# A change to a kernel

A Trainium2 kernel in raw Bass. Each change is traced through the code before it is run; then its result is given, and at the end why.

## The inputs

From the reference program:

~~~python
D_MODEL = 1024
BATCH = 1
SEQ = 512
DEPTH = 1
DEC_BATCH = 8
DEC_SEQ = 1
PAST_LEN = 4096
PAGE_SIZE = 128
PLE_DIM = 256
A_WIDTH = D_MODEL
A_GROUPS = 8
A_GROUP_DIM = A_WIDTH // A_GROUPS
A_CHUNK = 128
GLA_HEADS = 4
GLA_DK = D_MODEL // 2 // GLA_HEADS
GLA_DV = D_MODEL // GLA_HEADS
GLA_RANK = 16
GLA_TAU = 16.0
GLA_CHUNK = 16
PEER_HEADS = 8
PEER_NKEYS = 128
PEER_N = PEER_NKEYS * PEER_NKEYS
PEER_DKEY = 256
PEER_TOPK = 16
PEER_BLOCK = 128
DEEPNORM_ALPHA = (2.0 * DEPTH) ** 0.25
DEEPNORM_BETA = (8.0 * DEPTH) ** -0.25
LN_EPS = 1e-5
IN_SIZES = (A_WIDTH, A_WIDTH, GLA_HEADS * GLA_DK, GLA_HEADS * GLA_DK, GLA_HEADS * GLA_DV, GLA_HEADS * GLA_DV, GLA_RANK, D_MODEL, D_MODEL)
IN_COLS = sum(IN_SIZES)
kernel_name = 'hybrid_gmlp_gla_peer_decoder_step'
_drawn_inputs = setup_inputs
def setup_inputs(seed: int = 0) -> dict:
    key = jax.random.key(seed)
    ks = jax.random.split(key, 32)
    def nrm(k, shape, scale):
        return jax.random.normal(k, shape, jnp.float32) * scale
    return {
        'x_prompt': nrm(ks[0], (BATCH, SEQ, D_MODEL), 1.0),
        'x_sample': nrm(ks[1], (DEC_BATCH, DEC_SEQ, D_MODEL), 1.0),
        'state_gla': nrm(ks[2], (DEPTH, DEC_BATCH, GLA_HEADS, GLA_DK, GLA_DV), 0.5),
        'p_prompt': nrm(ks[3], (DEPTH, BATCH, SEQ, PLE_DIM), 1.0),
        'p_sample': nrm(ks[4], (DEPTH, DEC_BATCH, DEC_SEQ, PLE_DIM), 1.0),
        'w_in': nrm(ks[5], (DEPTH, D_MODEL, IN_COLS), D_MODEL ** -0.5),
        'w_s': nrm(ks[6], (DEPTH, A_GROUPS, A_CHUNK, A_CHUNK), A_CHUNK ** -0.5),
        'b_s': 1.0 + nrm(ks[7], (DEPTH, A_GROUPS, A_CHUNK), 0.1),
        'ln_v_g': 1.0 + nrm(ks[8], (DEPTH, A_WIDTH), 0.05),
        'ln_v_b': nrm(ks[9], (DEPTH, A_WIDTH), 0.02),
        'w_gk': nrm(ks[10], (DEPTH, GLA_RANK, GLA_HEADS * GLA_DK), GLA_RANK ** -0.5),
        'b_gk': nrm(ks[11], (DEPTH, GLA_HEADS * GLA_DK), 0.1),
        'gla_norm_g': 1.0 + nrm(ks[12], (DEPTH, GLA_DV), 0.05),
        'w_br_a': nrm(ks[13], (DEPTH, A_WIDTH, D_MODEL), A_WIDTH ** -0.5),
        'w_br_b': nrm(ks[14], (DEPTH, GLA_HEADS * GLA_DV, D_MODEL), (GLA_HEADS * GLA_DV) ** -0.5),
        'w_o': nrm(ks[15], (DEPTH, D_MODEL, D_MODEL), DEEPNORM_BETA * D_MODEL ** -0.5),
        'ln1_g': 1.0 + nrm(ks[16], (DEPTH, D_MODEL), 0.05),
        'ln1_b': nrm(ks[17], (DEPTH, D_MODEL), 0.02),
        'peer_wq': nrm(ks[18], (DEPTH, D_MODEL, PEER_HEADS * PEER_DKEY), D_MODEL ** -0.5),
        'peer_keys': nrm(ks[19], (DEPTH, PEER_HEADS, 2, PEER_NKEYS, PEER_DKEY // 2), (PEER_DKEY // 2) ** -0.5),
        'peer_u': nrm(ks[20], (DEPTH, PEER_N, D_MODEL), D_MODEL ** -0.5),
        'peer_v': nrm(ks[21], (DEPTH, PEER_N, D_MODEL), DEEPNORM_BETA),
        'ln2_g': 1.0 + nrm(ks[22], (DEPTH, D_MODEL), 0.05),
        'ln2_b': nrm(ks[23], (DEPTH, D_MODEL), 0.02),
        'w_pe': nrm(ks[24], (DEPTH, PLE_DIM, D_MODEL), PLE_DIM ** -0.5),
        'w_pg': nrm(ks[25], (DEPTH, D_MODEL, D_MODEL), D_MODEL ** -0.5),
    }
def setup_inputs(seed=0):
    import zlib
    import numpy as np
    out = dict(_drawn_inputs(seed))
    spreads = {}
    factors = {'ln_v_b': 2.857, 'ln2_b': 3.224}
    for name, (base, spread) in spreads.items():
        noise = np.random.default_rng([zlib.crc32(name.encode()), seed]).standard_normal(out[name].shape)
        drawn = base * np.exp(spread * noise) if base else spread * noise
        out[name] = __import__('jax').numpy.asarray(drawn.astype(out[name].dtype))
    for name, factor in factors.items():
        out[name] = (out[name] * factor).astype(out[name].dtype)
    return out
~~~

## The kernel

This version passes the check below. Parts that the changes do not touch are left out, as marked.

~~~python
import math
from contextlib import ExitStack
import concourse.bass as bass
from concourse import mybir
F32 = mybir.dt.float32
U32 = mybir.dt.uint32
ALU = mybir.AluOpType
ACT = mybir.ActivationFunctionType
AX = mybir.AxisListType
D = 1024
T, S = 512, 8
N = T + S
NT = T // 128
KC = D // 128
G = 8
H, DK, DV, RANK = 4, 128, 256, 16
PH, NK, TOPK = 8, 128, 16
SLOTS = PH * TOPK
EPS = 1e-5
ALPHA = 2.0 ** 0.25
TAU = 16.0
NEG = -3.0e38
BC = 256
BLOCKS = [f"{name}{i}" for name, width in (("q", H * DK), ("k", H * DK), ("v", D), ("va", D), ("ua", D), ("r", D),
                                           ("ga", D), ("gb", D), ("bra", D), ("brb", D)) for i in range(width // BC)]
TILES = ((0, 1), (2, 3, NT))
NG = (256, 256 + S)
CW = 256 + S
RING = 3
ROUTE_PARTS = 7
AHEAD = 4
ITERS = NT * PH
UB, VB = 6, 10
LATE, END = 15, ITERS - 1
X2_OF_FIRST = 2 * PH
PAIR = 2 * TOPK
SAMPLE_ROUTES_AT = 21
SAMPLE_DOTS_AT, SAMPLE_SUMS_AT = 26, 28
REST_AT = {0: 18, 1: 20, 2: 27, NT: 30}
def group(j):
    return 0 if j < 2 else 1
def rows(j):
    return 128 if j < NT else S
def cols(j):
    return slice(128 * j, 128 * j + rows(j))
def local(j):
    return slice(128 * (j % 2), 128 * (j % 2) + 128) if j < NT else slice(256, CW)
def columns(g, name):
    return [("job", g, name, i, c) for i in range(2 if name in ("q", "k") else 4) for c in range(2)]
def natural(g, name, i):
    return [("job", g, name, i, j) for j in TILES[g]]
def weave(a, b):
    out, done = [], 0
    for i, e in enumerate(a):
        out.append(e)
        upto = (i + 1) * len(b) // len(a)
        out += b[done:upto]
        done = upto
    return out
def mixers(g):
    j0, j1 = TILES[g][:2]
    q = columns(g, "q")
    out = [("job", g, "low", 0)] + q[:2] + [("job", g, "decay", h) for h in range(H)] + [("soft", g)] + q[2:]
    out += [("scan", g)] + columns(g, "k")
# ... lines 65 to 90 left out
def out_rows(g):
    return [("job", g, "wo", i, j) for i in range(4) for j in TILES[g]]
def queries(g):
    return [("job", g, "wq", i, j) for i in range(PH) for j in TILES[g]]
def cost(e):
    if e[0] == "job":
        return {"low": 1.5, "decay": 1.0, "wo": 3.8, "wq": 3.8, "att": 1.2, "o": 1.6, "kv": 1.0, "ot": 1.0, "z": 2.0,
                "outer": 1.4, "os": 3.2, "sk": 1.0, "t1": 1.0, "t2": 1.0}.get(e[2], 3.6)
    return 1.0
def spread_over(events, first, last):
    table, total, run = {}, sum(cost(e) for e in events), 0.0
    start = first[0] * TOPK + first[1]
    n = last[0] * TOPK + last[1] - start + 1
    for e in events:
        at = start + min(int(run / total * n), n - 1)
        table.setdefault(divmod(at, TOPK), []).append(e)
        run += cost(e)
    return table
def turn(g, name, j):
    return [("job", g, name, half, j) for half in range(2)]
def rest(j):
    return turn(1, "t2", j) + [("job", 1, w, s, j) for s in range(4) for w in ("pg", "pe")]
def choice(j, h):
    parts = [("route", j, h, part) for part in range(ROUTE_PARTS)]
    return parts[:2] + [("q turn", j, h), ("scores", j, h)] + parts[2:]
def choices_at():
    table = {}
    def put(events, step, slots):
        for e, k in zip(events, slots):
            table.setdefault(divmod(TOPK * step + k, TOPK), []).append(e)
    for r in range(1, ITERS):
        if r == 1:
            put(choice(0, 1), -1, (1, 2, 2, 3, 4, 5, 6, 7, 8))
        elif r - 3 in range(SAMPLE_ROUTES_AT - 1, SAMPLE_ROUTES_AT + 2):
            put(choice(*divmod(r, PH)), r - 3, (8, 9, 10, 11, 12, 13, 14, 15, 15))
        elif r == 2 * PH:
            put(choice(*divmod(r, PH)), r - 3, (7, 9, 10, 11, 13, 15, 16, 18, 20))
        else:
            put(choice(*divmod(r, PH)), r - 3, (5, 7, 8, 10, 12, 14, 16, 18, 20))
    for half in range(2):
        put(choice(NT, half), SAMPLE_ROUTES_AT + half, (0, 1, 2, 3, 4, 5, 6, 7, 7))
    put([("samples",)], SAMPLE_ROUTES_AT + 1, (7,))
    return table
def plan():
    x1 = [[("x1", j, part) for part in range(2)] for j in range(NT + 1)]
    wo, wq = out_rows(0), queries(0)
    out = mixers(0) + wo[:7] + x1[0][:1] + wo[7:] + x1[0][1:] + turn(0, "t1", 0) + wq[:1]
    out += choice(0, 0)
    out += x1[1] + turn(0, "t1", 1) + wq[1:2]
    second = out_rows(1) + [e for j in TILES[1] for e in x1[j]]
    second += [e for j in TILES[1] for e in turn(1, "t1", j)]
    wq2 = queries(1)
    behind = spread_over(wq[2:] + mixers(1) + second + wq2[:1], (-1, 0), (13, 6))
    behind.update(spread_over(wq2[1:], (13, 10), (15, 15)))
    for j, at in REST_AT.items():
        for k, e in enumerate(rest(j)):
            behind.setdefault((at, k + 2), []).append(e)
    choices = choices_at()
    for n in range(-1, ITERS + 1):
        for k in range(TOPK):
            if n == SAMPLE_DOTS_AT and k % 2 == 0:
                out.append(("sample dot", k // 2))
            if n == SAMPLE_SUMS_AT and k == 0:
                out.append(("sample weights",))
            if n == SAMPLE_SUMS_AT and k in (2, 3, 10, 11):
                out.append(("job", 1, "ssum", k % 2, k // 8))
            if n == SAMPLE_SUMS_AT + 1 and k in (5, 7):
                out.append(("x2", NT, k // 2 - 2))
            if n + 1 < ITERS:
                out.append(("dots", n + 1, k))
            if n == ITERS and k == 1:
                out.append(("embed",))
            if n > PH and n % PH == 1 and k == 1:
                out.append(("y", n // PH - 1))
            if n > 2 * PH and n % PH == 1 and k in (1, 3):
                out.append(("x2", n // PH - 1, k // 2))
            if n == X2_OF_FIRST and k in (9, 11):
                out.append(("x2", 0, k // 2 - 4))
            if n in range(ITERS) and k == 1:
                out.append(("weights", n))
                if n % 2:
                    out.append(("spread", n // 2))
            if n >= 1 and k % 4 == 3:
                out.append(("sums", n - 1, k - 3))
            b = (TOPK * (n - SAMPLE_DOTS_AT) + k + 1) // 2
            if k % 2 and b in range(S):
                out += [("job", 1, "row", b, s) for s in range(2)]
            out += choices.get((n, k), [])
            out += behind.get((n, k), [])
        if n + 1 < ITERS:
            out.append(("gelu", n + 1))
    out += [("x2", NT - 1, part) for part in range(2)] + turn(1, "t2", NT - 1)
    out += [e for i in range(4) for e in (("job", 1, "pg", i, NT - 1), ("gate", i))]
    return out
PLAN = plan()
JOB = {e: n for n, e in enumerate(e for e in PLAN if e[0] == "job")}
ON_DVE = ("kv", "ot", "outer", "brb", "z", "bra", "wo", "pe", "row", "ssum")
ACT_DONE = {e: n + 1 for n, e in enumerate(e for e in JOB if e[2] not in ON_DVE)}
DVE_DONE = {e: n + 1 for n, e in enumerate(e for e in JOB if e[2] in ON_DVE)}
JOB_AT = list(JOB)
BANKS = 3
FIRST = 32 - S
def stream_of(g):
    order = [(name, 2 if name in ("q", "k") else 4) for name in ("q", "k", "v", "r", "gb", "brb", "va", "ua", "ga", "bra")]
    out = [(g, name, i) for name, n in order for i in ((2, 3, 0, 1) if name == "gb" else range(n))]
    out += [(g, "wo", i, half) for i in range(2) for half in range(2)]
    return out + [(g, "wq", i, half) for i in range(PH // 2) for half in range(2)]
STREAM = stream_of(0) + stream_of(1)
AT = {b: s for s, b in enumerate(STREAM)}
def last_job(b):
    return max(n for e, n in JOB.items() if e[1:3] == b[:2] and e[3] // (2 if b[1] in ("wo", "wq") else 1) == b[2])
def numbers(keys):
    return {k: n for n, k in enumerate(keys)}
ROUTE = numbers(e[1:3] for e in PLAN if e[0] == "route" and e[3] == 0)
LN = numbers(e[:2] for e in PLAN if e[0] in ("vln", "x1", "x2") and e[2] == 0)
X2 = numbers(e[1] for e in PLAN if e[0] == "x2" and e[2] == 0)
REST = numbers(e[4] for e in PLAN if e[0] == "job" and e[2:4] == ("pg", 3))
PT_IN = {j: sum(16 if i == NT else 128 for i in list(REST)[:REST[j] + 1]) for j in REST}
U_SAMPLE, V_SAMPLE = (SAMPLE_DOTS_AT + 1) * TOPK, (SAMPLE_SUMS_AT - 1) * TOPK
def u_number(n, k):
    before = k // 2 + 1 if n == SAMPLE_DOTS_AT + 1 else S if n > SAMPLE_DOTS_AT else 0
    return n * TOPK + k + before
def u_sample(b):
    return U_SAMPLE + 3 * b
def v_number(n, k):
    before = 4 * (1 + k // 8) if n == SAMPLE_SUMS_AT - 1 else S if n >= SAMPLE_SUMS_AT else 0
    return n * TOPK + k + before
def v_sample(b):
    return V_SAMPLE + b % 4 + 12 * (b // 4)
def places(first, total, more):
    free, out, uses, holder = list(range(first)), [], {}, {}
    for m in range(total):
        free = more.get(m, []) + free
        slot = free.pop(0)
        out.append((slot, uses.get(slot, 0), holder.get(slot)))
        uses[slot], holder[slot] = uses.get(slot, 0) + 1, m
        free.append(slot)
    return out
U_LATE, V_LATE, V_END = u_number(LATE + 1, 0), v_number(LATE - 1, 0), v_number(END - 1, 4)
U_PLACE = places(UB, u_number(ITERS - 1, TOPK - 1) + 1, {U_LATE: [UB]})
U_LAST = sorted((m, slot) for slot, m in {p[0]: m for m, p in enumerate(U_PLACE)}.items())
V_PLACE = places(VB, v_number(ITERS - 1, TOPK - 1) + 1,
                 {V_LATE: [VB, VB + 1], V_END: [VB + 2 + slot for _, slot in U_LAST]})
def tokens_of(k):
    return 8 * (k % 4) + k // 4
def decoder_step(nc, x_all, x_t, state, p_t, w_blk, w_gkl, w_gk, b_gk, ws_t, ws0, b_s, lnv_g, lnv_b, gn_g,
                 w_o, ln1_g, ln1_b, w_q, keys_t, u_tab, v_tab, ln2_g, ln2_b, w_pe, w_pg,
                 y_all, st_p, st_s, cv_p, cv_s):
    with ExitStack() as ctx:
        def sem(name):
            return ctx.enter_context(nc.semaphore(name))
        def tensor(name, shape, dt=F32):
            return ctx.enter_context(nc.sbuf_tensor(name, shape, dt))
        WORDS = 51944
# ... lines 245 to 248 left out
        def at(off, *shape, dtype=F32):
            n = math.prod(shape)
            assert off + n <= WORDS, (off, n)
            placed.append(off)
            t = nc.alloc_sbuf_tensor_at(f"at{off}_{len(placed)}", [128, *shape], dtype, offset=base + 4 * off)
            return t[(slice(None),) * (1 + len(shape))]
        place = [0]
        def room(n):
            place[0] += n
            return place[0] - n
        def take(*shape):
            return at(room(math.prod(shape)), *shape)
        TW = KC * CW
        O_RING = room(RING * 2048)
        ring = [at(O_RING + 2048 * i, KC, BC) for i in range(RING)]
        ring_wide = [at(O_RING + 2048 * i, KC // 2, 512) for i in range(RING)]
        keysT = take(2 * PH, NK)
        O_X1 = room((NT + 1) * D)
        x1 = at(O_X1, NT + 1, D)
        O_LNA = room(2 * D)
        lna_g, lna_b = at(O_LNA, D), at(O_LNA + D, D)
        ln2g, ln2b = lna_g, lna_b
        O_WS = place[0]
        wsT = take(G, 128)
        Sst = take(H, DV)
        gkl, wgk = take(CW)[0:RANK], take(H * DK)[0:RANK]
        gl = take(KC, RANK)
        bsrow = take(G * 128)[0:1]
        ubuf = [take(D) for _ in range(UB)]
        vbuf = [take(D) for _ in range(VB)]
        wpadV = [take(PAIR, 32) for _ in range(2)]
        Q = [take(PH, 256) for _ in range(2)]
        onehot = take(2, TOPK, TOPK)
        scores = onehot.rearrange("p a b c -> p (a b c)")[:, 0:2 * NK].rearrange("p (a b) -> p a b", a=2)
        cand = onehot.rearrange("p a b c -> p (a b c)")[:, 2 * NK:2 * NK + TOPK * TOPK]
        qT = take(2, 128)
        O_X, O_QK, O_R = room(TW), room(TW), room(TW)
        xT, qkT, rT = (at(o, KC, CW) for o in (O_X, O_QK, O_R))
        gbT, x1T, uaT = qkT, qkT, rT
        O_L = room(2592)
# ... lines 289 to 295 left out
        S0 = at(O_X1 + 2 * D, S, DV)
        mask, ones = take(128), take(128)
        aP = take(128)
        assert place[0] == WORDS, place[0]
        wpg = [at(O_RING, KC, 512), at(O_QK, KC, 512)]
# ... lines 301 to 303 left out
        idxS, gatesS = at(O_L + 1024, 2, TOPK, dtype=U32), at(O_L + 1056, 2, TOPK)
        idxT, gateT = at(O_L + 1088, PAIR, dtype=U32), at(O_L + 1120, PAIR)
        wpad = at(O_L + 1280, S, S)
        hS, aS = (at(O_L + 1344 + S * i, S) for i in range(2))
        qS = at(O_L + 1392, 2, 256)
        vbuf += [at(O_WS + D * i, D) for i in range(2)]
        ubuf.append(at(O_WS + 2 * D, D))
        vbuf += ubuf
        hS2 = at(O_L + 1376, 2, S)
        def values(j):
            return x1[:, 2 + j % 2, :] if j < NT else x1[:, NT, :]
        def q_of(j, h):
            return Q[j % 2][:, h, :] if j < NT else qS[:, h, :]
# ... lines 317 to 319 left out
        wgt, wT = tensor("wgt", [128, 2, PAIR]), tensor("wT", [128, 2, PAIR])
        idxV = [tensor(f"idxV{i}", [128, PAIR], U32) for i in range(4)]
        vals, e12 = (tensor(n, [128, 2, TOPK]) for n in ("vals", "e12"))
        abf = vals
# ... lines 324 to 342 left out
        Y = ctx.enter_context(nc.psum_tensor("Y", [128, 2, 512], F32))
        PJ = ctx.enter_context(nc.psum_tensor("PJ", [128, BANKS, 512], F32))
        R = ctx.enter_context(nc.psum_tensor("R", [128, 512], F32))
        XD = ctx.enter_context(nc.psum_tensor("XD", [128, 1024], F32))
# ... lines 347 to 360 left out
        var_ok, sd_ok, vn_ok, m_ok, x1_ok, x2_ok = (sem(n) for n in ("var_ok", "sd_ok", "vn_ok", "m_ok", "x1_ok", "x2_ok"))
        varr_ok, sdr_ok, nmr_ok, qn_ok, qt_done, qt_ok, s_done, sc_ok, exp_in, exp_ok, route_ok, idxv_ok = (sem(n) for n in (
            "varr_ok", "sdr_ok", "nmr_ok", "qn_ok", "qt_done", "qt_ok", "s_done", "sc_ok", "exp_in", "exp_ok", "route_ok", "idxv_ok"))
        u_in = [sem(f"u_in{i}") for i in range(len(ubuf))]
        v_in = [sem(f"v_in{i}") for i in range(len(vbuf))]
# ... lines 366 to 371 left out
        def _(sp):
            def load_block(s):
                b = STREAM[s]
                if s >= RING:
                    sp.wait_ge(pj_done, last_job(STREAM[s - RING]) + 1)
                if b[1] == "wo":
                    sp.dma_start(ring_wide[s % RING], w_o[b[2]][:, 4 * b[3]:4 * b[3] + 4, :]).then_inc(blk_in[s % RING], 16)
                elif b[1] == "wq":
                    sp.dma_start(ring_wide[s % RING], w_q[b[2]][:, 4 * b[3]:4 * b[3] + 4, :]).then_inc(blk_in[s % RING], 16)
                else:
                    sp.dma_start(ring[s % RING], w_blk[BLOCKS.index(f"{b[1]}{b[2]}")]).then_inc(blk_in[s % RING], 16)
            def load_v_norm():
                sp.dma_start(lna_g, lnv_g.partition_broadcast(128)).then_inc(lnv_in, 16)
                sp.dma_start(lna_b, lnv_b.partition_broadcast(128)).then_inc(lnv_in, 16)
            def load_p(j):
                if j == NT:
                    sp.dma_start(pT[:, :, 0:S], p_t[:, :, cols(j)]).then_inc(pt_in, 16)
                    return
                for c in range(2):
                    natural_order = p_t[:, c, cols(j)].rearrange("p (j b i) -> p b j i", j=4, b=4)
                    for b in range(4):
                        sp.dma_start(pT[:, c, 32 * b:32 * b + 32].rearrange("p (j i) -> p j i", j=4),
                                     natural_order[:, b]).then_inc(pt_in, 16)
# ... lines 395 to 412 left out
            for s, b in enumerate(STREAM):
                both.setdefault(last_job(b), []).append(s)
            rest_order = list(REST)
            for e in PLAN:
                if e[0] == "job":
# ... lines 418 to 420 left out
                    if e == ("job", 0, "ga", 3, 1):
                        sp.wait_ge(pj_done, JOB[e] + 1)
                        sp.dma_start(xT, x_t[:, :, 256:N]).then_inc(x2_in, 16)
                    if e == ("job", 1, "wq", PH - 1, NT):
                        sp.wait_ge(x1_ok, NT + 1)
                        sp.dma_start(ln2g, ln2_g.partition_broadcast(128)).then_inc(ln2_in, 16)
# ... lines 427 to 451 left out
                    if e[2:4] == ("pe", 3):
# ... lines 453 to 460 left out
                        else:
                            natural_order = y_all[cols(j), :].rearrange("(j c i) d -> c j i d", j=4, c=4)
                            for c in range(4):
                                sp.dma_start(natural_order[c], x1[32 * c:32 * c + 32, j, :]).then_inc(y_out, 16)
                elif e[0] == "gate" and e[1] % 2:
                    half = slice(512 * (e[1] // 2), 512 * (e[1] // 2) + 512)
                    sp.wait_ge(x3_ok, 4 * REST[NT - 1] + e[1] + 1)
                    natural_order = y_all[cols(NT - 1), half].rearrange("(j c i) d -> c j i d", j=4, c=4)
                    for c in range(4):
                        sp.dma_start(natural_order[c], x1[32 * c:32 * c + 32, NT - 1, half]).then_inc(y_out, 16)
                elif e[0] == "vln" and e[2] == 1:
                    j = e[1]
                    if j >= 3:
# ... lines 474 to 483 left out
            sp.wait_ge(cv_out, 32)
            sp.wait_ge(s0_out, 16 * H)
            sp.wait_ge(y_out, 16 * (4 * NT + 5))
        @block.gpsimd
        def _(pool):
            pool.memset(ident[:, :], 0.0).then_inc(pool_chain, 1)
            pool.memset(mask, 1.0).then_inc(pool_chain, 1)
            pool.memset(ones, 1.0).then_inc(const_ok, 1)
            pool.memset(qpad[:, :, :], 0.0).then_inc(const_ok, 1)
            pool.iota(iotau[:, :], pattern=[[1, TOPK]], base=0, channel_multiplier=0).then_inc(pool_chain, 1)
            pool.wait_ge(pool_chain, 3)
            pool.tensor_copy(iota16[:, :], iotau[:, :]).then_inc(const_ok, 1)
            pool.affine_select(out=ident[:, :], in_=ident[:, :], compare_op=ALU.not_equal, fill=1.0, base=0,
                               pattern=[[-1, 128]], channel_multiplier=1).then_inc(const_ok, 1)
            pool.affine_select(out=mask, in_=mask, compare_op=ALU.is_ge, fill=0.0, base=0,
                               pattern=[[1, 128]], channel_multiplier=-1).then_inc(const_ok, 1)
            def gather_u(m, rows_of):
                slot, _, held_by = U_PLACE[m]
                if held_by is not None:
                    pool.wait_ge(u_used, held_by + 1)
                pool.indirect_dma_start(ubuf[slot], None, u_tab, bass.IndirectOffsetOnAxis(rows_of, 0)).then_inc(
                    u_in[slot], 16)
            def gather_v(m, rows_of):
                slot, _, held_by = V_PLACE[m]
                if held_by is not None:
                    pool.wait_ge(v_used, held_by + 1)
                elif slot >= VB + 2:
                    pool.wait_ge(u_used, dict((s, u) for u, s in U_LAST)[slot - VB - 2] + 1)
                pool.indirect_dma_start(vbuf[slot], None, v_tab, bass.IndirectOffsetOnAxis(rows_of, 0)).then_inc(
                    v_in[slot], 16)
            for n in range(-1, ITERS + 1):
                if n + 1 < ITERS:
                    pool.wait_ge(route_ok, ROUTE[divmod(n + 1, PH)] + 1)
                if n == SAMPLE_DOTS_AT:
                    pool.wait_ge(ids_ok, 2)
                if n >= 1:
                    pool.wait_ge(idxv_ok, (n - 1) // 2 + 1)
                if n == LATE:
                    pool.wait_ge(pj_done, JOB["job", 1, "bra", 3, 1] + 1)
                    pool.wait_ge(stp_out, 16)
                for k in range(TOPK):
                    if n == SAMPLE_DOTS_AT and k % 2 == 0:
                        gather_u(u_sample(k // 2), idxT[:, FIRST + k // 2:FIRST + k // 2 + 1])
                    if n == SAMPLE_SUMS_AT and k % 8 == 0:
                        for b in range(k // 2, k // 2 + 4):
                            gather_v(v_sample(b), idxT[:, FIRST + b:FIRST + b + 1])
                    if n + 1 < ITERS:
                        gather_u(u_number(n + 1, k), idx[:, (n + 1) % AHEAD, k:k + 1])
                    if n >= 1:
                        g = tokens_of((n - 1) % 2 * TOPK + k)
                        gather_v(v_number(n - 1, k), idxV[(n - 1) // 2 % 4][:, g:g + 1])
        @block.scalar
        def _(act):
            chain = [0]
            def link(ins):
                chain[0] += 1
                ins.then_inc(act_chain, 1)
                act.wait_ge(act_chain, chain[0])
            def evacuate(e):
                _, g, name, i, c = e if len(e) == 5 else (*e, None)
                ng = NG[g]
                src = PJ[:, JOB[e] % BANKS, :]
                act.wait_ge(pj_done, JOB[e] + 1)
                if name == "low":
                    act.activation(gkl[:, 0:ng], src[0:RANK, 0:ng], ACT.Copy).then_inc(pj_act, 1)
                elif name == "decay":
                    act.activation(logT[:, i, 0:ng], src[:, 0:ng], ACT.Identity, bias=bgk[:, i:i + 1]).then_inc(pj_act, 1)
                elif name in ("q", "k"):
                    act.activation(qkT[:, (0 if name == "q" else H) + 2 * i + c, 0:ng], src[:, 0:ng], ACT.Copy,
                                   scale=DK ** -0.5 if name == "q" else 1.0).then_inc(pj_act, 1)
                elif name == "r":
                    if (i, c) == (0, 0):
                        act.wait_ge(mid_ok, g + 1)
                    act.activation(rT[:, 2 * i + c, 0:ng], src[:, 0:ng], ACT.Silu).then_inc(pj_act, 1)
                elif name == "gb":
                    act.activation(gbT[:, 2 * i + c, 0:ng], src[:, 0:ng], ACT.Sigmoid).then_inc(pj_act, 1)
                elif name == "ua":
                    act.activation(uaT[:, 2 * i + c, 0:ng], src[:, 0:ng], ACT.Gelu_apprx_tanh).then_inc(pj_act, 1)
                elif name == "ga":
                    act.activation(gaT[:, 2 * i + c, 0:ng], src[:, 0:ng], ACT.Sigmoid).then_inc(pj_act, 1)
                elif name == "v":
                    p = rows(c)
                    act.activation(values(c)[0:p, BC * i:BC * i + BC], src[0:p, 0:BC], ACT.Copy).then_inc(pj_act, 1)
                elif name == "va":
                    p = rows(c)
                    if g and i == 0:
                        act.wait_ge(s0_out, 16 * H)
                    act.activation(values(c)[0:p, BC * i:BC * i + BC], src[0:p, 0:BC], ACT.Gelu_apprx_tanh).then_inc(pj_act, 1)
                elif name == "wq":
# ... lines 573 to 578 left out
                    if g:
                        act.wait_ge(qt_done, ROUTE[c - 2, PH - 1] + 1)
                    act.activation(q_of(c, i), src[:, 0:256], ACT.Copy).then_inc(pj_act, 1)
                elif name == "att":
# ... lines 583 to 599 left out
            def soft_logs(g):
                act.wait_ge(pj_act, ACT_DONE["job", g, "decay", H - 1])
                tmp, src = rT[:, 0:H, 0:NG[g]], logT[:, :, 0:NG[g]]
                link(act.activation(tmp, src, ACT.Abs))
                link(act.activation(tmp, tmp, ACT.Exp, scale=-1.0))
                act.activation(tmp, tmp, ACT.Ln, bias=1.0).then_inc(soft_part, 1)
# ... lines 606 to 622 left out
            def head_outputs(j, first, n, p, src):
                for i in range(n):
                    last = act.activation(oN[j % 2][0:p, first + i, :], src[0:p, i * DV:(i + 1) * DV], ACT.Square,
                                          accum_out=ss[0:p, j % 2, first + i:first + i + 1])
                link(last)
                act.activation(oN[j % 2][0:p, first:first + n, :], src[0:p, 0:n * DV].rearrange("p (a b) -> p a b", a=n),
                               ACT.Copy).then_inc(pj_act, 1)
# ... lines 630 to 644 left out
            def turned(j, h):
                r = ROUTE[j, h]
                act.wait_ge(qt_done, r + 1)
                act.activation(qT, R[:, 0:256].rearrange("p (a b) -> p a b", a=2), ACT.Copy).then_inc(qt_ok, 1)
            def take_scores(j, h):
                r = ROUTE[j, h]
                act.wait_ge(s_done, r + 1)
                if r:
                    act.wait_ge(route_ok, r)
                act.activation(scores, R[:, 256:512].rearrange("p (a b) -> p a b", a=2), ACT.Copy).then_inc(sc_ok, 1)
            def spread(m):
                act.wait_ge(w_ok, m + 1)
                if m >= 2:
                    act.wait_ge(v_used, v_number(2 * m - 3, TOPK - 1) + 1)
                act.wait_ge(ap_ok, 2)
                for j in range(4):
                    b = slice(32 * j, 32 * j + 32)
                    dst = wpadV[m % 2].rearrange("p a b -> p (a b)").rearrange("p (c x) -> p c x", c=4)
                    last = act.activation(dst[b, :, 8 * j:8 * j + 33 * 7 + 1:33],
                                          wT[b, m % 2, :].rearrange("p (c i) -> p c i", c=4), ACT.Copy)
                last.then_inc(wpv_ok, 1)
            act.wait_ge(small_in, 32)
            for e in PLAN:
                what, args = e[0], e[1:]
                if what == "job":
                    if e in ACT_DONE:
                        evacuate(e)
                elif what == "soft":
                    soft_logs(*args)
                elif what == "decays":
                    decays(*args)
                elif what == "rms":
                    j = args[0]
                    p = rows(j)
                    act.wait_ge(ms_ok, j + 1)
                    act.activation(sdO[0:p, :], ss[0:p, j % 2, :], ACT.Sqrt).then_inc(sdo_ok, 1)
                elif what in ("vln", "x1", "x2") and args[1] == 0:
                    p, i = rows(args[0]), int(what == "x2")
                    act.wait_ge(var_ok, LN[what, args[0]] + 1)
                    act.activation(sd[i][0:p, :], mv[i][0:p, 1:2], ACT.Sqrt).then_inc(sd_ok, 1)
                elif what == "route":
                    route(*args)
                elif what == "q turn":
                    turned(*args)
                elif what == "scores":
                    take_scores(*args)
                elif what == "gelu":
                    n = args[0]
                    act.wait_ge(h_ok, n + 1)
                    act.activation(hact[:, n % 2, :], hraw[:, n % 2, :], ACT.Gelu_apprx_tanh).then_inc(g_ok, 1)
                elif what == "spread":
                    spread(*args)
                elif what == "sample dot" and args[0] == S - 1:
                    act.wait_ge(hs_ok, 1)
                    act.activation(aS, hS, ACT.Gelu_apprx_tanh).then_inc(gs_ok, 1)
        @block.vector
        def _(v):
            chain = [0]
            def count(ins):
                chain[0] += 1
                ins.then_inc(dve_chain, 1)
            def link(ins):
                count(ins)
                v.wait_ge(dve_chain, chain[0])
# ... lines 709 to 713 left out
            def constants():
                v.wait_ge(ws_in, 16)
                v.wait_ge(row_in, 48)
                v.tensor_tensor(wsT, wsT, mask.unsqueeze(1).broadcast_to([128, G, 128]), ALU.mult).then_inc(cst_v, 1)
                v.tensor_copy(bs0[:, :, :], bsrow.rearrange("p (a b) -> p a b", a=G)[:, :, 0:1].broadcast_to(
                    [1, G, S])).then_inc(cst_v, 1)
                v.tensor_tensor(dg[:, :, :], ident[0:S, 0:S].unsqueeze(1).broadcast_to([S, G, S]),
                                w00[:, :].unsqueeze(2).broadcast_to([S, G, S]), ALU.mult).then_inc(cst_v, 1)
            def scan(g):
                v.wait_ge(soft_part, g + 1)
                ng = NG[g]
                link(v.scalar_tensor_tensor(out=logT[:, :, 0:ng], in0=logT[:, :, 0:ng], scalar=0.0, in1=rT[:, 0:H, 0:ng],
                                            op0=ALU.min, op1=ALU.subtract))
                for j in TILES[g][:2]:
                    for h in range(H):
                        c = logT[:, h, local(j)]
                        count(v.tensor_tensor_scan(c, ones, c, 0.0, ALU.mult, ALU.add))
                v.wait_ge(dve_chain, chain[0])
                def column(c):
                    return logT[:, :, c:c + 1].rearrange("p a b -> p (a b)")
                j0, j1 = TILES[g][:2]
                for j in (j0, j1):
                    m = column(128 * (j % 2) + 63)
                    count(v.tensor_scalar(mid[:, j, 0, :], m, -1.0 / TAU, None, ALU.mult))
                    count(v.tensor_scalar(mid[:, j, 1, :], m, 1.0 / TAU, None, ALU.mult))
                if g:
                    count(v.tensor_copy(fac[:, NT, :], column(63)))
                count(v.tensor_tensor(fac[:, j1, :], column(255), column(191), ALU.subtract))
                link(v.tensor_tensor(fac[:, j0, :], column(127), column(63), ALU.subtract))
                link(v.tensor_tensor(fac[:, j0, :], fac[:, j0, :], column(191), ALU.add))
                v.sem_inc(mid_ok, 1)
# ... lines 745 to 759 left out
            def output_norm(j):
                p = rows(j)
                v.wait_ge(pj_act, ACT_DONE["job", group(j), "o", 1, j] if j < NT else ACT_DONE["job", 1, "os", H - 1, NT])
                v.tensor_scalar(ss[0:p, j % 2, :], ss[0:p, j % 2, :], 1.0 / DV, EPS, ALU.mult, ALU.add).then_inc(ms_ok, 1)
                v.wait_ge(sdo_ok, j + 1)
                link(v.reciprocal(ss[0:p, j % 2, :], sdO[0:p, :]))
                v.tensor_tensor(oN[j % 2][0:p], oN[j % 2][0:p], ss[0:p, j % 2, :].unsqueeze(2).broadcast_to([p, H, DV]),
                                ALU.mult).then_inc(on_ok, 1)
            def sample_head(h):
                v.wait_ge(pj_act, ACT_DONE["job", 1, "sk", 0, NT])
                v.wait_ge(e_ok, NT + 1)
                if h:
                    v.wait_ge(pj_done, JOB["job", 1, "os", h - 1, NT] + 1)
                v.tensor_tensor(kpad, knatS[:, h, :].unsqueeze(1).broadcast_to([S, S, 128]),
                                ident[0:S, 0:S].unsqueeze(2).broadcast_to([S, S, 128]), ALU.mult).then_inc(kpad_ok, 1)
                v.tensor_copy(qpad[:, :, :].rearrange("p a b -> p (a b)")[:, 0:S * S:S + 1],
                              qkT[:, h, 256:CW]).then_inc(kpad_ok, 1)
            def layernorm(what, j, part):
                p, i = rows(j), int(what == "x2")
                t = values(j)[0:p] if what == "vln" else x1[0:p, j, :]
                if part == 0:
                    if what == "vln":
                        v.wait_ge(pj_act, ACT_DONE["job", group(j), "va", 3, j])
                    elif what == "x1":
                        v.wait_ge(pj_dve, DVE_DONE["job", group(j), "wo", 3, j])
                    elif j == NT:
                        v.wait_ge(pj_dve, DVE_DONE["job", 1, "ssum", 1, 1])
                    elif j < NT - 1:
                        v.wait_ge(y_read, j + 1)
# ... lines 789 to 796 left out
                loaded, n, gain, shift, done = {
                    "vln": (lnv_in, 32 * (group(j) + 1), lna_g, lna_b, vn_ok),
                    "x1": (ln1_in, 32 * (group(j) + 1), lna_g, lna_b, x1_ok),
                    "x2": (ln2_in, 32, ln2g, ln2b, x2_ok)}[what]
                v.wait_ge(sd_ok, LN[what, j] + 1)
                link(v.reciprocal(rs[i][0:p, :], sd[i][0:p, :]))
                v.wait_ge(loaded, n)
                if what == "x2":
                    for q in (slice(0, 512), slice(512, D)):
                        src = Y[:, q.start // 512, :] if j == NT - 1 else t[:, q]
# ... lines 807 to 813 left out
                v.scalar_tensor_tensor(out=t, in0=t, scalar=rs[i][0:p, 0:1], in1=shift[0:p], op0=ALU.mult,
                                       op1=ALU.add).then_inc(done, 1)
            def combine(e):
                _, g, name, i, c = e
                src, n = PJ[:, JOB[e] % BANKS, :], DVE_DONE[e]
                v.wait_ge(pj_done, JOB[e] + 1)
                if name == "kv":
# ... lines 821 to 861 left out
                if name == "z":
# ... lines 863 to 866 left out
                    return
                if name == "row":
                    m = u_sample(i)
                    slot, before, _ = U_PLACE[m]
# ... lines 871 to 880 left out
                if name == "ssum":
                    t = x1[0:S, NT, 512 * i:512 * i + 512]
                    if c:
                        v.wait_ge(pj_dve, DVE_DONE["job", 1, "ssum", i, 0])
                    v.scalar_tensor_tensor(out=t, in0=t, scalar=1.0 if c else ALPHA, in1=src[0:S, :], op0=ALU.mult,
                                           op1=ALU.add).then_inc(pj_dve, 1)
# ... lines 887 to 910 left out
            def top16(vals16, inds16, src):
                link(v.max(vals16[:, 0:8], src))
                link(v.max_index(inds16[:, 0:8], vals16[:, 0:8], src))
                link(v.match_replace(src, vals16[:, 0:8], src, NEG))
                link(v.max(vals16[:, 8:16], src))
                link(v.max_index(inds16[:, 8:16], vals16[:, 8:16], src))
            def route(j, h, part):
# ... lines 918 to 955 left out
                else:
                    v.wait_ge(exp_ok, r + 1)
                    link(v.reciprocal(soft[0:p, 2:3], soft[0:p, 1:2]))
                    m = (j * PH + h) % AHEAD
                    gate_out, idx_out = (gates[:, m, :], idx[:, m, :]) if j < NT else (gatesS[:, h, :], idxS[:, h, :])
                    v.tensor_scalar(gate_out[0:p], ex[0:p, :], soft[0:p, 2:3], None, ALU.mult)
                    link(v.scalar_tensor_tensor(out=idx_out[0:p], in0=e12[0:p, 0, :], scalar=float(NK),
                                                in1=e12[0:p, 1, :], op0=ALU.mult, op1=ALU.add))
                    v.sem_inc(route_ok, 1)
                    if j < NT and h % 2:
                        pair = (j * PH + h) // 2
                        if pair >= 4:
                            v.wait_ge(v_used, v_number(2 * (pair - 4) + 1, TOPK - 1) + 1)
                        v.transpose(idxV[pair % 4][:, :], idx[:, m - 1:m + 1, :].rearrange("p a b -> p (a b)")).then_inc(
                            idxv_ok, 1)
            def dot(n, k):
                m = u_number(n, k)
                if n % PH == 0 and k == 0:
                    v.wait_ge(x1_ok, n // PH + 1)
                    link(v.tensor_copy(XD[:, :], x1[:, n // PH, :]))
                slot, before, _ = U_PLACE[m]
                v.wait_ge(u_in[slot], 16 * (before + 1))
                t = ubuf[slot]
                v.tensor_tensor_reduce(out=t, in0=t, in1=XD[:, :], scale=1.0, scalar=0.0, op0=ALU.mult,
                                       op1=ALU.add, accum_out=hraw[:, n % 2, k:k + 1]).then_inc(u_used, 1)
                if k == TOPK - 1:
                    v.wait_ge(u_used, m + 1)
                    v.sem_inc(h_ok, 1)
            def weights(n):
                m, part = n // 2, slice(n % 2 * TOPK, n % 2 * TOPK + TOPK)
                v.wait_ge(g_ok, n + 1)
                link(v.tensor_tensor(wgt[:, m % 2, part], hact[:, n % 2, :], gates[:, n % AHEAD, :], ALU.mult))
                if n % 2:
                    if m >= 2:
                        v.wait_ge(wpv_ok, m - 1)
                    v.transpose(wT[:, m % 2, :], wgt[:, m % 2, :]).then_inc(w_ok, 1)
            for e in PLAN:
                what, args = e[0], e[1:]
                if what == "job":
                    if e in DVE_DONE and e[2] != "row":
                        combine(e)
                    if e[2] == "att":
                        v.wait_ge(pj_done, JOB[e] + 1)
                        v.tensor_tensor(attS, PJ[:, JOB[e] % BANKS, 0:256].rearrange("p (a b) -> p a b", a=2),
                                        mask.unsqueeze(1).broadcast_to([128, 2, 128]), ALU.mult).then_inc(att_ok, 1)
                elif what == "scan":
                    scan(*args)
                    if args[0] == 0:
                        constants()
                elif what == "decays":
                    decayed(*args)
                elif what == "rms":
                    output_norm(*args)
                elif what == "head":
                    sample_head(*args)
                elif what in ("vln", "x1", "x2"):
                    layernorm(*e)
                elif what == "gate":
                    i = args[0]
                    q = slice(256 * i, 256 * i + 256)
                    v.wait_ge(em_ok, 1)
                    v.wait_ge(pj_act, ACT_DONE["job", 1, "pg", i, NT - 1])
                    link(v.tensor_tensor(sg[:, q], sg[:, q], XD[:, q], ALU.mult))
                    v.tensor_tensor(x1[:, NT - 1, q], x1[:, NT - 1, q], sg[:, q], ALU.add).then_inc(x3_ok, 1)
                elif what == "y":
                    j = args[0]
                    v.wait_ge(y_done, j + 1)
                    v.tensor_copy(x1[:, j, :].rearrange("p (a b) -> p a b", a=2), Y[:, :, :]).then_inc(y_read, 1)
                elif what == "route":
                    route(*args)
                elif what == "dots":
                    dot(*args)
                elif what == "weights":
                    weights(*args)
                elif what == "samples":
                    v.transpose(idxT, idxS.rearrange("p a b -> p (a b)")).then_inc(ids_ok, 1)
                    v.transpose(gateT, gatesS.rearrange("p a b -> p (a b)")).then_inc(ids_ok, 1)
                    link(v.memset(wpad, 0.0))
                elif what == "sample dot":
                    for half in range(2):
                        combine(("job", 1, "row", args[0], half))
                elif what == "sample weights":
                    v.wait_ge(gs_ok, 1)
                    v.wait_ge(ids_ok, 2)
                    v.tensor_tensor(wpad.rearrange("p a b -> p (a b)")[:, 0:S * S:S + 1], aS, gateT[:, FIRST:32],
                                    ALU.mult).then_inc(wpad_ok, 1)
        @block.tensor
        def _(pe):
            mm = nc.tensor.matmul
            def block_of(*b):
                s = AT[b]
                pe.wait_ge(blk_in[s % RING], 16 * (s // RING + 1))
                return s % RING
            def job(e):
# ... lines 1050 to 1052 left out
                if n >= BANKS:
                    if JOB_AT[n - BANKS] in ACT_DONE:
                        pe.wait_ge(pj_act, ACT_DONE[JOB_AT[n - BANKS]])
                    else:
                        pe.wait_ge(pj_dve, DVE_DONE[JOB_AT[n - BANKS]])
                if name == "low":
                    pe.wait_ge(gl_in, 16)
                    if g:
                        pe.wait_ge(x2_in, 16)
                    for k in range(KC):
                        if g == 0 and k % 2 == 0:
                            pe.wait_ge(x_in[k // 2], 16)
                        last = mm(out[0:RANK, 0:ng], gl[:, k, :], xT[:, k, 0:ng], start=k == 0, stop=k == KC - 1)
# ... lines 1066 to 1158 left out
                elif name in ("t1", "t2"):
# ... lines 1160 to 1164 left out
                    for a in range(4):
                        k = 4 * i + a
                        last = nc.tensor.transpose(out[:, a * 128:a * 128 + p], x1[0:p, c, k * 128:(k + 1) * 128],
                                                   ident[0:p, 0:p])
                elif name == "row":
                    pe.wait_ge(x1_ok, NT + 1)
                    last = mm(out, ident[0:S, i:i + 1].broadcast_to([S, 128]), x1[0:S, NT, 512 * c:512 * c + 512], start=True,
                              stop=True)
                elif name == "ssum":
                    pe.wait_ge(wpad_ok, 1)
                    for b in range(4 * c, 4 * c + 4):
                        m = v_sample(b)
                        slot, before, _ = V_PLACE[m]
                        pe.wait_ge(v_in[slot], 16 * (before + 1))
                        last = mm(out[0:S, :], wpad[:, b, :], vbuf[slot][:, 512 * i:512 * i + 512], start=b % 4 == 0,
                                  stop=b % 4 == 3)
                else:
                    src = {"bra": uaT, "brb": rT}.get(name, xT)
                    if name == "bra":
                        pe.wait_ge(pj_dve, DVE_DONE["job", g, "z", 1, TILES[g][-1]])
                    elif name == "brb":
                        pe.wait_ge(pj_dve, DVE_DONE["job", g, "ot", 1, TILES[g][-1]])
                    w = ring[block_of(g, name, i)]
                    for k in range(KC):
                        last = mm(out[:, 0:ng], w[:, k, 128 * c:128 * c + 128], src[:, k, 0:ng], start=k == 0,
                                  stop=k == KC - 1)
                last.then_inc(pj_done, 1)
                if name == "ssum" and i:
                    pe.wait_ge(pj_done, n + 1)
                    pe.sem_inc(v_used, 4)
            def turn_queries(j, h):
                r, q = ROUTE[j, h], q_of(j, h)
                pe.wait_ge(qn_ok, 2 * r + 2)
                if r:
                    pe.wait_ge(sc_ok, r)
                for i in range(2):
                    last = nc.tensor.transpose(R[:, i * 128:i * 128 + 128], q[:, 128 * i:128 * i + 128], ident[:, :])
                last.then_inc(qt_done, 1)
            def make_scores(j, h):
# ... lines 1204 to 1214 left out
                last.then_inc(s_done, 1)
            def sums(n, k):
                d = n * TOPK + k
                j, first, final = n // PH, d % SLOTS == 0, d % SLOTS == SLOTS - 4
                if first:
                    if j:
# ... lines 1221 to 1224 left out
                if d % PAIR == 0:
                    pe.wait_ge(wpv_ok, d // PAIR + 1)
                four = [V_PLACE[v_number(n, k + i)][0] for i in range(4)]
                for m in range(v_number(n, k), v_number(n, k) + 4):
                    slot, before, _ = V_PLACE[m]
                    pe.wait_ge(v_in[slot], 16 * (before + 1))
# ... lines 1231 to 1238 left out
                if final:
                    pe.wait_ge(v_used, v_number(n, k + 3) + 1)
                    pe.sem_inc(y_done, 1)
            pe.wait_ge(const_ok, 5)
            for e in PLAN:
# ... lines 1244 to 1250 left out
                elif what == "embed":
                    pe.wait_ge(h_ok, ITERS)
                    pe.wait_ge(pt_in, PT_IN[NT - 1])
                    for i in range(2):
# ... lines 1255 to 1260 left out
def kernel(**inputs):
# ... lines 1262 to 1265 left out
    def chunked(w, width):
        r, c = w.shape
        return w.reshape(r // 128, 128, c // width, width).transpose(2, 1, 0, 3)
# ... lines 1269 to 1309 left out
    for name, t in ins.items():
        arrays[f"in_{name}"] = np.ascontiguousarray(t)
        aps.append(nc.dram_tensor(f"in_{name}", t.shape, F32, kind="ExternalInput").ap())
    for name, shape in outs.items():
        aps.append(nc.dram_tensor(f"out_{name}", shape, F32, kind="ExternalOutput").ap())
# ... lines 1315 to 1322 left out
~~~

## The check

Each version is built for the chip and then run in the instruction-level simulator with its race detector on. The run must end, and the outputs must be finite and agree with the reference within bounds. A version can fail by a data race, a semaphore race, a deadlock, NaN or inf, wrong values, a read of memory that it has not written, or a refusal by the build. The simulator fills memory that was never written with NaN and refuses most reads of bytes that still belong to an earlier tile. The race detector takes semaphore waits and drains, with what follows from them, as order. Queue order serves between TensorE's matmuls and transposes, except in the row-tile case below; on another engine it does not order a compute instruction's write after an earlier compute instruction's read, whatever the distance. It also counts as data races, when nothing orders them, two engines on one PSUM bank and 32-partition quadrant, reads included; two matmuls from different row tiles of one tiling mode into one bank and quadrant; and two Pool instructions in which different Q7 cores both read or both write the same 16 partitions, the cores being counted from each operand's start partition. A wait on an engine's compute instruction covers its earlier compute instructions. Most reads of SBUF or PSUM bytes last written under another tensor's name are refused, padding included.

## Change 1, to the kernel above

~~~diff
--- before.py
+++ after.py
@@ -31,6 +31,7 @@
 AHEAD = 4
 ITERS = NT * PH
 UB, VB = 6, 10
+LAG = 4
 LATE, END = 15, ITERS - 1
 X2_OF_FIRST = 2 * PH
 PAIR = 2 * TOPK
@@ -126,7 +127,7 @@
         elif r == 2 * PH:
             put(choice(*divmod(r, PH)), r - 3, (7, 9, 10, 11, 13, 15, 16, 18, 20))
         else:
-            put(choice(*divmod(r, PH)), r - 3, (5, 7, 8, 10, 12, 14, 16, 18, 20))
+            put(choice(*divmod(r, PH)), r - 3, (2, 4, 8, 9, 12, 14, 16, 18, 20))
     for half in range(2):
         put(choice(NT, half), SAMPLE_ROUTES_AT + half, (0, 1, 2, 3, 4, 5, 6, 7, 7))
     put([("samples",)], SAMPLE_ROUTES_AT + 1, (7,))
@@ -145,14 +146,16 @@
     for j, at in REST_AT.items():
         for k, e in enumerate(rest(j)):
             behind.setdefault((at, k + 2), []).append(e)
+            if e[2] == "pe":
+                behind.setdefault((at, k + 4), []).append(("take", e))
     choices = choices_at()
-    for n in range(-1, ITERS + 1):
-        for k in range(TOPK):
+    for n in range(-1, ITERS + 2):
+        for k in range(TOPK if n <= ITERS else LAG):
             if n == SAMPLE_DOTS_AT and k % 2 == 0:
                 out.append(("sample dot", k // 2))
             if n == SAMPLE_SUMS_AT and k == 0:
                 out.append(("sample weights",))
-            if n == SAMPLE_SUMS_AT and k in (2, 3, 10, 11):
+            if n == SAMPLE_SUMS_AT and k in (6, 7, 14, 15):
                 out.append(("job", 1, "ssum", k % 2, k // 8))
             if n == SAMPLE_SUMS_AT + 1 and k in (5, 7):
                 out.append(("x2", NT, k // 2 - 2))
@@ -160,25 +163,26 @@
                 out.append(("dots", n + 1, k))
             if n == ITERS and k == 1:
                 out.append(("embed",))
-            if n > PH and n % PH == 1 and k == 1:
+            if PH < n < ITERS and n % PH == 1 and k == LAG:
                 out.append(("y", n // PH - 1))
-            if n > 2 * PH and n % PH == 1 and k in (1, 3):
-                out.append(("x2", n // PH - 1, k // 2))
+            if 2 * PH < n < ITERS and n % PH == 1 and k in (5, 7):
+                out.append(("x2", n // PH - 1, k // 2 - 2))
             if n == X2_OF_FIRST and k in (9, 11):
                 out.append(("x2", 0, k // 2 - 4))
             if n in range(ITERS) and k == 1:
+                out.append(("gelu", n))
+            if n in range(ITERS) and k == 3:
                 out.append(("weights", n))
                 if n % 2:
                     out.append(("spread", n // 2))
-            if n >= 1 and k % 4 == 3:
-                out.append(("sums", n - 1, k - 3))
+            d = TOPK * (n - 1) + k - 3 - LAG
+            if d % 4 == 0 and d in range(ITERS * TOPK):
+                out.append(("sums", *divmod(d, TOPK)))
             b = (TOPK * (n - SAMPLE_DOTS_AT) + k + 1) // 2
             if k % 2 and b in range(S):
                 out += [("job", 1, "row", b, s) for s in range(2)]
             out += choices.get((n, k), [])
             out += behind.get((n, k), [])
-        if n + 1 < ITERS:
-            out.append(("gelu", n + 1))
     out += [("x2", NT - 1, part) for part in range(2)] + turn(1, "t2", NT - 1)
     out += [e for i in range(4) for e in (("job", 1, "pg", i, NT - 1), ("gate", i))]
     return out
@@ -511,27 +515,29 @@
                     pool.wait_ge(u_used, dict((s, u) for u, s in U_LAST)[slot - VB - 2] + 1)
                 pool.indirect_dma_start(vbuf[slot], None, v_tab, bass.IndirectOffsetOnAxis(rows_of, 0)).then_inc(
                     v_in[slot], 16)
-            for n in range(-1, ITERS + 1):
+            for n in range(-1, ITERS + 2):
                 if n + 1 < ITERS:
                     pool.wait_ge(route_ok, ROUTE[divmod(n + 1, PH)] + 1)
                 if n == SAMPLE_DOTS_AT:
                     pool.wait_ge(ids_ok, 2)
-                if n >= 1:
-                    pool.wait_ge(idxv_ok, (n - 1) // 2 + 1)
                 if n == LATE:
                     pool.wait_ge(pj_done, JOB["job", 1, "bra", 3, 1] + 1)
                     pool.wait_ge(stp_out, 16)
-                for k in range(TOPK):
+                for k in range(TOPK if n <= ITERS else LAG):
                     if n == SAMPLE_DOTS_AT and k % 2 == 0:
                         gather_u(u_sample(k // 2), idxT[:, FIRST + k // 2:FIRST + k // 2 + 1])
-                    if n == SAMPLE_SUMS_AT and k % 8 == 0:
-                        for b in range(k // 2, k // 2 + 4):
-                            gather_v(v_sample(b), idxT[:, FIRST + b:FIRST + b + 1])
                     if n + 1 < ITERS:
                         gather_u(u_number(n + 1, k), idx[:, (n + 1) % AHEAD, k:k + 1])
-                    if n >= 1:
-                        g = tokens_of((n - 1) % 2 * TOPK + k)
-                        gather_v(v_number(n - 1, k), idxV[(n - 1) // 2 % 4][:, g:g + 1])
+                    m, i = divmod(TOPK * (n - 1) + k - LAG, TOPK)
+                    if m not in range(ITERS):
+                        continue
+                    if i == 0:
+                        pool.wait_ge(idxv_ok, m // 2 + 1)
+                    if m == SAMPLE_SUMS_AT - 1 and i % 8 == 0:
+                        for b in range(i // 2, i // 2 + 4):
+                            gather_v(v_sample(b), idxT[:, FIRST + b:FIRST + b + 1])
+                    g = tokens_of(m % 2 * TOPK + i)
+                    gather_v(v_number(m, i), idxV[m // 2 % 4][:, g:g + 1])
         @block.scalar
         def _(act):
             chain = [0]
@@ -992,12 +998,14 @@
             for e in PLAN:
                 what, args = e[0], e[1:]
                 if what == "job":
-                    if e in DVE_DONE and e[2] != "row":
+                    if e in DVE_DONE and e[2] not in ("row", "pe"):
                         combine(e)
                     if e[2] == "att":
                         v.wait_ge(pj_done, JOB[e] + 1)
                         v.tensor_tensor(attS, PJ[:, JOB[e] % BANKS, 0:256].rearrange("p (a b) -> p a b", a=2),
                                         mask.unsqueeze(1).broadcast_to([128, 2, 128]), ALU.mult).then_inc(att_ok, 1)
+                elif what == "take":
+                    combine(args[0])
                 elif what == "scan":
                     scan(*args)
                     if args[0] == 0:
~~~

### Trace

1. Diff inventory.
 - `LAG = 4` is new.
 - `choices_at`: the general slots go from (5, 7, 8, 10, ...) to (2, 4, 8, 9, ...). This touches `Q`, `R`, the routing temporaries and semaphores.
 - `rest(j)`: each `pe` job gets a `("take", e)` two slots later. This touches PJ banks and `pj_dve`.
 - The step loop now runs to `ITERS + 1`, the last step with 4 slots.
 - `ssum` moves to k 6, 7, 14, 15; `y` to k=4; `x2` to 5, 7; `gelu` to k=1; `weights`/`spread` to k=3; `sums` back by 4 slots.
 - Pool: v gathers move back by 4 slots and the `idxv_ok` wait moves inside.
 - DVE: `pe` is combined at `take`.

2. Sums at the ends. `d = TOPK*(n-1)+k-3-LAG`. n=1,k=3 gives -4, which is excluded. n=1,k=7 gives 0. n=17,k=3 gives 252, that is (15,12). n=33,k=3 gives 508, that is (31,12). All 128 groups appear once and in order. Pool: n=1,k=4 gives (0,0), and n=33,k=0..3 gives (31,12..15). This closes.

3. Is a v gather still possible before the sum that needs it? Gather d sits at position 16+d+4 and its group of four at 16+g+7, so gather g+3 is at the same slot. Both moved by 4. With ten slots, gather d waits for d-10, whose group is at most at 16+(d-10)+7, seven positions earlier. For the late slots, `V_LATE` = (14,0) is now gathered at n=15,k=4, after the two waits at `n == LATE`. `V_END` = (30,4) is gathered at n=31,k=8, after every u gather, and `u_used` is waited on. This closes.

4. Sample numbering. `v_number(27,0)` = 432+4 follows samples 432..435, and samples 4..7 are 444..447. Pool issues four samples at m=27, i=0 and i=8, in that order. On PE, (26,12) is at n=28,k=3, ssum c=0 at k 6 and 7, and (27,0) at k=7 after ssum. (27,4) is at k=11, ssum c=1 at 14 and 15, and (27,8) at k=15 after it. `v_used` counts agree with the numbers. This closes.

5. `y` and Y. The final sum of tile 0 (d=124) lands at n=9,k=3, `y` at k=4, and the next first sum at k=7. The same holds at n=17 and 25. n=33 is excluded by `n < ITERS`, and `x2` of tile 3 follows the loop. This closes.

6. `gelu`, `weights`, `spread`. Dots (n,15) are at (n-1,15), gelu n at (n,1), weights at (n,3). `hraw[n % 2]` is next written at (n+1,0), after `weights` has waited on `g_ok`. Spread of pair m is at (2m+1,3), its first sum at (2m+1,7). `gates` slot r%4 is rewritten by route r at (r-2,4), or at (r-3,15) for r=23..25. Weights(r-4) is at (r-4,3), earlier and linked. This closes.

7. `take`. In `rest`, pe0..pe3 sit at slots 5, 7, 9, 11 and the takes at 7, 9, 11, 13. At slot 7 the take of pe0 was appended before job pe1. Does another DVE job come between and upset `DVE_DONE`? Rests are at n=18, 20, 27, 30, rows at 25..26, ssum at 28, and the group-1 work ends by (15,15), so none does. Job pg2 reuses pe0's bank three jobs later, at slot 8, after the take at 7. This closes as far as printed; the body of `combine` for `pe` is partly left out.

8. New route slots, steady state. Route r has part 5 at (r-2,2) and part 6 at (r-2,4). Route r+1 has part 0 at (r-2,2) and part 1 at (r-2,4), each after r's event because `put` goes in order of r. Parts 2 to 6 of two routes do not mix. The temporaries of parts 0 and 1 are in left-out lines of `route`. The names `varr_ok`, `sdr_ok`, `nmr_ok`, `qn_ok` are separate from `exp_in` and `exp_ok`. The old plan already placed route 2's part 0 at slot 5 amid route 1's parts. No printed conflict.

9. Does q exist before part 0 reads it? `choice` puts parts 0 and 1 before `q turn`, and `turn_queries` waits `qn_ok` at 2r+2, so these parts prepare q. The source is `q_of(c, i)`, written by ACT when it evacuates `("job", g, "wq", i, c)`.
 - `queries(0)` orders (0,0), (0,1), (1,0), (1,1), (2,0), (2,1), ...
 - The first two are issued ahead; `wq[2:]` heads the list spread from (-1,0) to (13,6), n = 208+6+16+1 = 231 slots.
 - wq(1,0) starts at cost 0, slot 0; wq(2,0) at cost 7.6, slot int(7.6*231/total).

10. The total. The 80 block column/row jobs of group 1 cost about 288, 15 `wq` jobs 57, 12 `wo` jobs 46, and x1 and t1 12. The rest of `mixers(1)` (partly left out) is estimated at 80. The total is near 480, giving int(3.6) = 3, so wq(2,0) is at (-1,3). A slot of 1 or less would need a total above 877. At an equal slot, `out += choices.get(...)` comes before `out += behind.get(...)`, so slot 2 would also be too late.

11. Route r=2. It takes the general branch at step -1. Before, part 0 was at slot 5, after wq(2,0). Now it is at slot 2, so `("route", 0, 2, 0)` precedes `("job", 0, "wq", 2, 0)` in `PLAN`. Other routes: r=1 part 0 at (-1,1) after slot 0, r=3 at (0,2) after wq(3,0) near (-1,7), r=16 keeps slot 7 after the spread end at (13,6), and r=17 at (14,2) after wq(1,2) near (13,13). Only r=2 is inverted.

12. Consequence. All engines walk `PLAN` in order.
 - DVE at part 0 needs ACT's evacuation of wq(2,0).
 - ACT walks the same event through `route(*args)`. Its body is left out, but the layer norms take their square root on ACT at part 0 after `var_ok`, and `varr_ok`/`sdr_ok` are the same pair for routes.
 - If ACT waits for route 2's `varr_ok` at part 0, it stands before its own evacuation of wq(2,0), while DVE stands waiting for it. That is a cycle.
 - If ACT's root came at part 1 (slot 4), it would evacuate at slot 3 and DVE would only stall.
 - If DVE did not wait for the evacuation, the read of `Q[0][:, 2, :]` would race or meet unwritten bytes.
 The special slots of r=16, just behind its `wq` job, agree with a plan that must keep this order.

13. Weighing. The shifted gathers, sums, sample jobs and takes close. The one inverted order is route 2 against wq(2,0), in the first step on every schedule. With the root on ACT at part 0 it is a deadlock. The remaining doubt is the left-out bodies of `route`. The forecast is a hang near the start.

Verdict before the run: it deadlocks (chance of passing: 27 in 100).

### Result

The version deadlocked.

~~~text
DeadlockException: Deadlock detected!
simulate(): machine quiescent with 18 timeline(s) still parked — deadlock:
  core 0 I-11547: parked on SemWait { wait: SyncWait { sync_type: semaphore, id: 156, ant_name: Some("qn_ok"), wait_mode: sem_ge_imm, wait_value: Some(6), wait_reg: None }, receive_overhead_ns: 12 }
  core 0 I-237: parked on SemWait { wait: SyncWait { sync_type: semaphore, id: 131, ant_name: Some("pj_done"), wait_mode: sem_ge_imm, wait_value: Some(117), wait_reg: None }, receive_overhead_ns: 0 }
  core 0 I-4902: parked on SemWait { wait: SyncWait { sync_type: semaphore, id: 153, ant_name: Some("varr_ok"), wait_mode: sem_ge_imm, wait_value: Some(3), wait_reg: None }, receive_overhead_ns: 8 }
  core 0 I-493: parked on SemWait { wait: SyncWait { sync_type: semaphore, id: 191, ant_name: Some("u_used"), wait_mode: sem_ge_imm, wait_value: Some(4), wait_reg: None }, receive_overhead_ns: 8 }
  core 0 I-6264: parked on SemWait { wait: SyncWait { sync_type: semaphore, id: 132, ant_name: Some("pj_act"), wait_mode: sem_ge_imm, wait_value: Some(78), wait_reg: None }, receive_overhead_ns: 7 }
[cut]
~~~

## Trying a fix

Steps 11 and 12 found it. The printed part of the cut message fits `r=2`: `varr_ok` 3 is `r + 1`, `qn_ok` 6 is `2 * r + 2`, `u_used` 4 is the stopped `dots`; `pj_act` 78 is likely wq(2,0). Only this route's first two parts need later slots.

~~~diff
--- before.py
+++ after.py
@@ -125,4 +125,6 @@
         elif r - 3 in range(SAMPLE_ROUTES_AT - 1, SAMPLE_ROUTES_AT + 2):
             put(choice(*divmod(r, PH)), r - 3, (8, 9, 10, 11, 12, 13, 14, 15, 15))
+        elif r == 2:
+            put(choice(*divmod(r, PH)), r - 3, (5, 7, 8, 9, 12, 14, 16, 18, 20))
         elif r == 2 * PH:
             put(choice(*divmod(r, PH)), r - 3, (7, 9, 10, 11, 13, 15, 16, 18, 20))
~~~

Route 2's part 0 returns to slot 5 of step -1, where the passing kernel had it, behind its `wq` job, so ACT evacuates before waiting on `varr_ok`. Its scores stay at slot 9, after route 1's part 6 at slot 8. Route 3 starts at (0, 2), behind its own job. The risk is a fault that the early hang hid, in the takes, the delayed gathers, or parts 0 and 1 of later routes sharing temporaries in left-out lines. Chance of passing: 83 in 100.

The patched version passed the check.

The pass confirms that route 2's order against its `wq` job was the fault; it was not run on a chip. The patch cures it and gives up only that route's earlier first two slots. "Only this route's first two parts need later slots" overstates it: part 1 could have kept slot 4 behind part 0 at 4, if the job stands at slot 3 as step 10 estimates. That `pj_act` is that job's wait rests on left-out lines of `route`.

## Why change 1 failed

The deciding rule is in the code: a wait in one engine's stream holds back everything behind it, so an engine must issue its own producing instruction before it waits on something that needs it. Before the change only the slot number kept that order, with part 0 of route 2 at slot 5. The Trainium skill's page on debugging hangs lists unsatisfiable semaphore waits as a cause, so a chip would hang too (not run).

The trace in hindsight. Steps 9 to 12 decided it. One false statement, harmless to the finding: step 12 says "All engines walk `PLAN` in order", but Pool runs `for n in range(-1, ITERS + 2)`.

Step 10 rested on a guess of 80 for left-out mixer jobs, and step 12 on the left-out body of `route`. The hang and the pass bear out what both were used for: the job stood behind part 0 at slot 2 and ahead of part 0 at slot 5. They do not confirm the 80 itself. Since the patched version passes, the moved sums, gathers, sample jobs and takes hold in the simulator, all together and none tested alone.

To carry over. When an event is moved earlier in a plan that several in-order engines share, place the first trips by hand against the event that produces its input, above all where that one is spread by cost. A consumer listed first can make one engine wait ahead of its own producing instruction.
